# A change to a kernel

A Trainium2 kernel in raw Bass. Each change is traced through the code before it is run; then its result is given, and at the end why.

## The inputs

From the reference program:

~~~python
D_MODEL = 1024
BATCH = 1
SEQ = 256
DEPTH = 2
CHUNK = 64
MEM_LEN = 256
N_MIXERS = 2
N_A = (DEPTH + 1) // 2
N_B = DEPTH // 2
D_LRU = D_MODEL // 2
LRU_BLOCKS = 8
LRU_BLK = D_LRU // LRU_BLOCKS
CONV_WIDTH = 4
LRU_C = 8.0
FOX_HEADS = 8
FOX_HD = 64
FOX_WIDTH = FOX_HEADS * FOX_HD
Q_BLOCK = 128
XA_HEADS = 4
XA_HD = 128
XA_WIDTH = XA_HEADS * XA_HD
D_FF = 4 * D_MODEL
EPS = 1e-6
NEG_INF = -1e30
HG_HEADS = 4
HG_DIM = 128
HG_WIDTH = HG_HEADS * HG_DIM
HG_CHUNK = 64
NSA_HEADS = 8
NSA_KV_HEADS = 2
NSA_GROUP = NSA_HEADS // NSA_KV_HEADS
NSA_DIM = 64
NSA_WIDTH = NSA_HEADS * NSA_DIM
NSA_KV_WIDTH = NSA_KV_HEADS * NSA_DIM
CMP_LEN = 32
CMP_STRIDE = 16
CMP_HIDDEN = 256
SLC_LEN = 64
SLC_TOP = 16
SLC_QBLOCK = 32
WINDOW = 512
SWA_QBLOCK = 128
N_BRANCH = 3
MIX_WIDTH = HG_WIDTH + NSA_WIDTH
D_FF_2 = ((8 * D_MODEL + 3 * 256 - 1) // (3 * 256)) * 256
ROPE_THETA = 10000.0
RMS_EPS = 1e-6
NEG = -1e30
FORCED_SCORE = 1e9
IN_WIDTH = sum(IN_SPLITS)
_drawn_inputs = setup_inputs
def setup_inputs(seed=0):
    out = dict(first_inputs(seed))
    for name, value in second_inputs(seed + 1).items():
        if name != "x":
            out[name + "_2"] = value
    return out
def setup_inputs(seed=0):
    import zlib
    import numpy as np
    out = dict(_drawn_inputs(seed))
    spreads = {}
    factors = {'norm_mem': 7.459,
     'xa_q_gain': 8.0,
     'xa_k_gain': 8.0,
     'b_rgate': 31.944,
     'b_igate': 26.403,
     'fox_q_gain': 8.0,
     'fox_k_gain': 8.0,
     'hg_lb_logits_2': 28.389,
     'hg_gnorm_2': 12.535,
     'q_gain_2': 8.0,
     'k_gain_2': 8.0,
     'cmp_pe_k_2': 8.0,
     'cmp_pe_v_2': 12.547,
     'b_forget': 30.8,
     'norm_ffn_2': 6.295}
    for name, (base, spread) in spreads.items():
        noise = np.random.default_rng([zlib.crc32(name.encode()), seed]).standard_normal(out[name].shape)
        drawn = base * np.exp(spread * noise) if base else spread * noise
        out[name] = __import__('jax').numpy.asarray(drawn.astype(out[name].dtype))
    for name, factor in factors.items():
        out[name] = (out[name] * factor).astype(out[name].dtype)
    return out
~~~

## The kernel

This version passes the check below. Parts that the changes do not touch are left out, as marked.

~~~python
from contextlib import ExitStack
import concourse.bass as bass
import numpy as np
from concourse import mybir
ACT = mybir.ActivationFunctionType
ALU = mybir.AluOpType
AX = mybir.AxisListType
F32 = mybir.dt.float32
F32R = mybir.dt.float32r
U32 = mybir.dt.uint32
P = 128
T = 256
TT = T // P
D = 1024
KT = D // P
EPS = 1e-6
NEG = -1e30
BLK = 512
UNIT = 1024
NRAW = 8
NSPLIT = 4
AHEAD = NSPLIT - 1
NSLOT = 12
SLOT = 1040
MLP_BLOCKS = 4 * D // BLK
D_FF2 = 2816
FFN_HALF = BLK // 2
FFN_BLOCKS = D_FF2 // FFN_HALF
# ... lines 29 to 35 stand in the diff
               ("csin", 32), ("cadd", 2 * NCMP), ("cmul", 2 * NCMP), ("hmask", 7 * 64), ("bd", 8)):
    CONST[_n] = (_at, _w)
    _at += _w
NCONST = _at
ROWG = {}
_at = 0
for _n, _w in (("xaq0", 128), ("xak0", 128), ("xaq1", 128), ("xak1", 128), ("foxq", 64), ("foxk", 64), ("bf", 8),
# ... lines 43 to 46 left out
COLG = {}
# ... lines 48 to 59 left out
        self.bank, self.turn, self.pos, self.need = bank, turn, None, None
def program(nc, a):
    ctx = ExitStack()
    with ctx:
# ... lines 64 to 68 left out
        xn = sb("xn", [P, TT, D])
        XT = (sb("XT_hi", [P, KT, T], F32R), sb("XT_lo", [P, KT, T], F32R))
        MX = (sb("MX_hi", [P, KT, T], F32R), sb("MX_lo", [P, KT, T], F32R))
# ... lines 72 to 75 left out
        gain = sb("gain", [P, 2, D])
        hrow = sb("hrow", [P, TT, BLK])
        scr = sb("scr", [P, NSLOT * SLOT])
        const = sb("const", [P, NCONST])
# ... lines 80 to 83 left out
        small = sb("small", [P, NSMALL])
        PS = [ctx.enter_context(nc.psum_tensor(f"ps{i}", [P, BLK], F32)) for i in range(8)]
        def slot(i, w):
            return scr[:, i * SLOT:i * SLOT + w]
        def cst(name, lo=0, w=None):
            at, full = CONST[name]
            return const[:, at + lo:at + lo + (full if w is None else w)]
        def rg(name, lo=0, w=None):
            at, full = ROWG[name]
            return rowg[:, at + lo:at + lo + (full if w is None else w)]
        def cg(name, lo=0, w=None):
            at, full = COLG[name]
            return colg[:, at + lo:at + lo + (full if w is None else w)]
        ident = cst("ident")
        small_at = {}
        def sm(name, w):
            if name not in small_at:
                at = sum(v for _, v in small_at.values())
                assert at + w <= NSMALL, name
                small_at[name] = (at, w)
            at, w0 = small_at[name]
            assert w0 == w, name
            return small[:, at:at + w]
        landed = [sem(f"landed{i}") for i in range(NRAW)]
# ... lines 108 to 112 left out
        bank_free = [sem(f"bank_free{i}") for i in range(8)]
        turn_hi = sem("turn_hi")
        events = {}
        def ev(name):
            if name not in events:
                events[name] = sem("ev_" + name)
            return events[name]
# ... lines 120 to 140 left out
        fills = {}
# ... lines 142 to 165 left out
        xflat = xn[:, :, :].rearrange("p t d -> p (t d)")
# ... lines 167 to 174 left out
        def _(pe):
            def fill(name, bank):
                f = open_fill(name, bank)
                if f.turn > 1:
                    pe.wait_ge(bank_free[bank], f.turn - 1)
# ... lines 180 to 185 left out
            def read_out(name):
                pe.wait_ge(bank_free[fills[name].bank], fills[name].turn)
            def unit(src, nk, pooled=False):
                g = state["pos"]
                units.append(src)
# ... lines 191 to 197 left out
                w = src.shape[1] // nk
                hi = whi[:, g % NSPLIT, 0:nk * w].rearrange("p (k n) -> p k n", k=nk)
                lo = wlo[:, g % NSPLIT, 0:nk * w].rearrange("p (k n) -> p k n", k=nk)
                return g, hi, lo, w
# ... lines 202 to 210 left out
            def linear(names, banks, srcs, nk, lhs, k0=0, kn=None, opened=True, closed=True, behind=None):
                kn = len(srcs) * nk if kn is None else kn
                outs = [PS[fills[n].bank] if not opened else fill(n, b) for n, b in zip(names, banks)]
                for i, src in enumerate(srcs):
                    g, hi, lo, w = unit(src, nk)
                    for j in range(nk):
                        k = k0 + i * nk + j
                        for tt, name in enumerate(names):
# ... lines 219 to 221 left out
                            m = products(outs[tt][:, 0:w], xh, xl, hi[:, j], lo[:, j],
# ... lines 223 to 227 left out
            def by_feature(names, banks, srcs, pair, behind=None):
                outs = [fill(n, b) for n, b in zip(names, banks)]
                for i, src in enumerate(srcs):
                    g, hi, lo, w = unit(src, 2)
                    for j in range(2):
                        k = 2 * i + j
                        for f, name in enumerate(names):
                            at = slice(f * P, (f + 1) * P)
                            m = products(outs[f][:, 0:T], hi[:, j, at], lo[:, j, at], pair[0][:, k, :], pair[1][:, k, :],
                                         k == 0, k == KT - 1, 1 if j == 0 and f == 0 and g else None)
                            if k == KT - 1:
# ... lines 239 to 241 left out
            def by_token(groups, between, after=False):
                held = []
                for tt in range(TT):
                    n = 0
                    for names, banks, srcs, nk, lhs, opened, closed in groups:
                        kn = len(srcs) * nk
                        for i, src in enumerate(srcs):
                            if (tt, n) in between:
                                between[(tt, n)]()
                            if tt == 0:
                                held.append(unit(src, nk, after and n == 1))
                            g, hi, lo, w = held[n]
                            if i == 0 and opened:
                                fill(names[tt], banks[tt])
                            for j in range(nk):
# ... lines 257 to 260 left out
                                m = products(PS[fills[names[tt]].bank][:, 0:w], xh, xl, hi[:, j], lo[:, j],
# ... lines 262 to 268 left out
            def turn(name, bank, tiles):
                out = fill(name, bank)
                at = 0
                for t in tiles:
                    p, f = t.shape
                    m = pe.transpose(out[0:f, at:at + p], t, ident[0:p, 0:p])
                    at += P
                close(name, m)
            def turn_norm(k, tt):
                for h in range(2):
                    pe.wait_ge(ev("xn"), 4 * k + 2 * tt + h + 1)
                    turn(f"n{k}.{tt}.{h}", 6 + h, [xn[:, tt, (4 * h + j) * P:(4 * h + j + 1) * P] for j in range(4)])
# ... lines 281 to 287 left out
            def out_rows(tag, tt, lo):
                turn(f"{tag}.{tt}", 6 + tt, [xn[:, tt, lo + j * P:lo + (j + 1) * P] for j in range(4)])
# ... lines 290 to 335 left out
            pe.wait_ge(ev("ident"), 16)
# ... lines 337 to 361 left out
            def out_proj(L, w, k, first_half, late, second_half):
                names = [f"out{L}.0.0", f"out{L}.0.1"]
                first_half()
                linear(names, [0, 1], [a[w][0]], 2, tok(MX), 0, KT)
                late(0)
                linear(names, [0, 1], [a[w][1]], 2, tok(MX), 2, KT, opened=False)
# ... lines 368 to 370 left out
                linear(names, [0, 1], [a[w][2], a[w][3]], 2, tok(MX), 4, KT, opened=False)
                block_by_token(f"out{L}.1", w, 1, tok(MX), [2, 3], {(1, 3): lambda: turn_norm(k, 0)})
            def mlp(L, w_in, w_out, blocks, kts, squared, k):
                n = kts // 2
                final = blocks - 1
                def inner(j):
                    if j == 0:
                        block_by_token(f"h{L}.0", w_in, 0, tok(XT), [4, 5], after_norm(k), True)
                        return
                    behind = {1: lambda: turned_hidden(0), 2: lambda: turned_hidden(1)} if j == 1 else {}
                    by_feature([f"h{L}.{j}.{f}" for f in range(4)], [2, 3, 6, 7] if j == 1 else [4, 5, 6, 7],
                               [a[w_in][4 * j + u] for u in range(4)], XT, behind)
# ... lines 383 to 408 left out
                if squared:
                    hidden_ready(final)
                    by_token([outer_part(final, nb) for nb in range(2)], next_norm)
                    state["act"] += TT
                else:
                    hidden_ready(final - 1)
                    by_token([outer_part(j, nb) for j in (final - 1, final) for nb in range(2)],
# ... lines 416 to 421 stand in the diff
                for tt in range(TT):
                    read_out(f"u.{tt}")
                    turn(f"uT.{tt}", 6 + tt,
                         [slot(2, 1024)[:, tt * BLK + f * P:tt * BLK + (f + 1) * P] for f in range(4)])
            block_of("xq0", "w_a", 1, tok(XT), [2, 3],
                     {0: u_turned, 2: lambda: turn_norm(1, 0), 3: lambda: turn_norm(1, 1)})
            for tt in range(TT):
# ... lines 429 to 440 left out
            block_of("gate", "w_a", 2, tok(XT), [0, 1])
# ... lines 442 to 453 left out
            block_by_token("q", "w_b", 0, tok(XT), [0, 1], after_norm(3), True)
            for tt in range(TT):
                turn_norm(4, tt)
            linear(["f.0", "f.1"], [4, 5], [a["w_f"][0]], KT, tok(XT))
            block_of("k", "w_b", 1, tok(XT), [2, 3])
# ... lines 459 to 468 left out
            block_of("v", "w_b", 2, tok(XT), [2, 3])
            block_of("xq1", "w_b", 3, tok(XT), [0, 1])
# ... lines 471 to 483 left out
            def mem_values(u):
                linear(["mv1.0", "mv1.1"], [2, 3], [a["w_kv1"][4 + u]], 2, tok(MX), 2 * u, KT, opened=(u == 0))
# ... lines 486 to 495 left out
            for L in (2, 3):
# ... lines 497 to 499 left out
                block_by_token(f"hf{L}", w, 0, tok(XT), [0, 1], after_norm(k), True)
                block_of(f"hq{L}", w, 1, tok(XT), [2, 3])
# ... lines 502 to 543 left out
                def hgrn_out():
                    for tt in range(TT):
                        read_out(f"hi{L}.{tt}")
# ... lines 547 to 578 left out
                block_of(f"A{L}", w, 2, tok(XT), [0, 1], {1: lambda: level(0), 3: lambda: level(1)})
                linear([f"B{L}.0", f"B{L}.1"], [2, 3], [a[f"w_d{L}"][u] for u in range(4)], 2, tok(XT),
                       behind={1: lambda: level(2), 3: cmp_turned})
                block_of(f"nq{L}", w, 3, tok(XT), [0, 1], {0: lambda: level(3), 2: lambda: level(4)})
                block_of(f"hi{L}", w, 4, tok(XT), [2, 3], {0: lambda: level(5), 2: lambda: level(6)})
                pe.wait_ge(ev("xclo"), i + 1)
                flat = tuple(h[:, :, :, :].rearrange("p a b c -> p (a b c)") for h in HT)
                for kv in range(2):
                    def windows(k_, tt):
                        at = kv * 1024 + k_ * 32
                        return flat[0][:, at:at + P], flat[1][:, at:at + P]
                    linear([f"ch{L}.{kv}"], [kv], [a[f"w_w{L}"][4 * kv + u] for u in range(4)], 4, windows,
                           behind={1: lambda: level(7 + kv)})
                block_of(f"hg{L}", w, 5, tok(XT), [2, 3], {0: ch_turned, 1: cmp_keys, 2: cmp_values, 3: hgrn_out})
# ... lines 593 to 633 left out
                               lambda h, t: slot(3, 1024)[:, t * BLK + 128 + (h // 4) * 64:t * BLK + 192 + (h // 4) * 64],
                               [0, 1])},
                    {0: cmp_scores, 2: cmp_probs, 3: cmp_out,
                     11: lambda: [(pe.wait_ge(ev("hrow"), 2 * i + tt + 1), out_rows(f"hr{L}", tt, 0)) for tt in range(TT)]})
                out_proj(L, f"w_o{L}", k + 1, lambda: [read_out(f"hr{L}.{tt}") for tt in range(TT)],
                         lambda tt: (pe.wait_ge(ev("nrow"), 2 * i + tt + 1), out_rows(f"nr{L}", tt, 512)), f"nr{L}")
                mlp(L, f"w_m{L}", f"w_n{L}", FFN_BLOCKS, 2, False, k + 1)
# ... lines 641 to 649 stand in the diff
                sp.dma_start(raw[:, g % NRAW, 0:src.shape[1]], src).then_inc(landed[g % NRAW], 16)
            for tt in range(TT):
                for nb in range(2):
                    f = fills[f"y3.{nb}.{tt}"]
                    sp.wait_ge(bank_free[f.bank], f.turn)
                sp.dma_start(a["out"][tt * P:(tt + 1) * P, :], x[:, tt, :]).then_inc(ev("stored"), 16)
            sp.wait_ge(ev("stored"), 32)
        @block.scalar
        def _(act):
            st = {"g": 0, "hi": 0}
            def splits(n):
                while st["g"] < min(n, len(units)):
                    g = st["g"]
                    w = units[g].shape[1]
                    act.wait_ge(landed[g % NRAW], 16 * (g // NRAW + 1))
                    if g >= NSPLIT:
                        act.wait_ge(unit_used, g - NSPLIT + 1)
                    act.activation(whi[:, g % NSPLIT, 0:w], raw[:, g % NRAW, 0:w], ACT.Copy).then_inc(split_hi, 1)
                    st["g"] += 1
            def full(name):
                f = fills[name]
                splits(f.pos + AHEAD)
                act.wait_ge(bank_full[f.bank], f.turn)
                return PS[f.bank]
            def free(name, ins):
                ins.then_inc(bank_free[fills[name].bank], 1)
            def copy_out(name, dst, src=None):
                ps = full(name)
                free(name, act.activation(dst, ps[:, :] if src is None else src(ps), ACT.Copy))
            def hi(name, dst, n=4, w=P):
                ps = full(name)
                src = ps[:, 0:n * w].rearrange("p (k t) -> p k t", k=n)
                act.activation(dst, src, ACT.Copy).then_inc(turn_hi, 1)
            def norm_hi(k, tt, pair):
                for h in range(2):
                    hi(f"n{k}.{tt}.{h}", pair[0][:, 4 * h:4 * h + 4, tt * P:(tt + 1) * P])
            def squares(tt, h, src):
                act.activation(xn[:, tt, h * BLK:(h + 1) * BLK], src[:, h * BLK:(h + 1) * BLK], ACT.Square,
                               accum_out=sm("ssq", 4)[:, 2 * tt + h:2 * tt + h + 1]).then_inc(ev("ssq"), 1)
            def soft(tags, between):
                steps = steps_of(tags)
                base = cnt["s"]
                def exps(n):
# ... lines 693 to 696 left out
                    for j in range(nh):
                        c = tt * H + h0 + j
                        src = (masked(tag, n) if causal else PS[fills[f"{tag}.s{i}"].bank])[:, j * klen:(j + 1) * klen]
                        kw = {"scale": sm("cq", 16)[:, c:c + 1]} if scaled else {}
                        m = act.activation(probs(tag, n)[:, j * klen:(j + 1) * klen], src, ACT.Exp,
# ... lines 702 to 705 left out
                    else:
                        free(f"{tag}.s{i}", m)
                exps(0)
                for n in range(len(steps)):
# ... lines 710 to 714 left out
                    copy_out(f"{tag}.t{i}", turned(tag, n))
                cnt["s"] += len(steps)
            cnt = {"s": 0, "hid": 0, "hid_sq": 0}
            def mem_turned(i, which):
                for tt in range(TT):
                    copy_out(f"{('xqT', 'mkT')[which]}{i}.{tt}",
                             memT(i, which).rearrange("p (h t) -> p h t", h=4)[:, :, tt * P:(tt + 1) * P],
                             lambda ps: ps[:, :].rearrange("p (h t) -> p h t", h=4))
            def mlp_side(L, blocks, kts, squared):
                for tt in range(TT):
                    ps = full(f"h{L}.0.{tt}")
                    if squared:
                        free(f"h{L}.0.{tt}", act.activation(hrow[:, tt, :], ps[:, :], ACT.Relu))
                    else:
                        act.activation(hrow[:, tt, 256:512], ps[:, 0:256], ACT.Tanh, scale=0.5).then_inc(ev("tanh"), 1)
                for tt in range(TT):
                    hi(f"ht{L}.0.{tt}", HT[0][:, 0, 0:kts, tt * P:(tt + 1) * P], kts)
                flat = hrow[:, :, :].rearrange("p a b -> p (a b)")
                for j in range(1, blocks):
                    for f in range(4 if squared else 2):
                        ps = full(f"h{L}.{j}.{f}")
# ... lines 736 to 738 left out
                        if squared:
                            free(f"h{L}.{j}.{f}", act.activation(dst, ps[:, 0:T], ACT.Relu))
                        else:
                            act.activation(dst, ps[:, 0:T], ACT.Tanh, scale=0.5).then_inc(ev("tanh"), 1)
# ... lines 743 to 745 left out
                    else:
                        for f in (2, 3):
                            act.wait_ge(bank_free[fills[f"h{L}.{j}.{f}"].bank], fills[f"h{L}.{j}.{f}"].turn)
                    at = 0 if squared else 2 * T
                    act.activation(HT[0][:, j % 2, 0:kts, :].rearrange("p f t -> p (f t)"),
                                   flat[:, at:at + kts * T], ACT.Copy).then_inc(turn_hi, 1)
                cnt["hid"] += blocks - 1
                cnt["hid_sq"] += blocks - 1 if squared else 0
            for tt in range(TT):
# ... lines 755 to 761 stand in the diff
            for tt in range(TT):
                copy_out(f"u.{tt}", slot(2, 1024)[:, tt * BLK:(tt + 1) * BLK])
            for tt in range(TT):
                act.wait_ge(ev("memin"), 32)
                act.wait_ge(bank_full[fills["n0.1.1"].bank], fills["n0.1.1"].turn)
                for h in range(2):
                    squares(tt, h, slot(tt, 1024))
            act.dma_start(const[:, P:], a["const"][:, P:]).then_inc(ev("tables"), 16)
            act.dma_start(w2c[:, :, :, :, :].rearrange("p a b c d -> p (a b c d)"), a["w2c"]).then_inc(ev("tables"), 16)
            for tt in range(TT):
                copy_out(f"uT.{tt}", slot(7, 1024).rearrange("p (f t) -> p f t", f=4)[:, :, tt * P:(tt + 1) * P],
                         lambda ps: ps[:, :].rearrange("p (f t) -> p f t", f=4))
            for tt in range(TT):
                norm_hi(1, tt, MX)
            act.wait_ge(ev("lamz"), 1)
            act.activation(sm("z4", 4), sm("z4", 4), ACT.Exp, scale=-1.0).then_inc(ev("lamexp"), 1)
            for tt in range(TT):
                copy_out(f"xq0.{tt}", slot(3, 1024)[:, tt * BLK:(tt + 1) * BLK])
            for tt in range(TT):
                copy_out(f"mk0.{tt}", slot(5, 1024)[:, tt * BLK:(tt + 1) * BLK])
            act.wait_ge(ev("lru_c"), 1)
            for g, dst in ((0, 1), (1, 2)):
                for half in range(2):
                    ps = full(f"rg{g}.{half}")
                    for j in range(2):
                        f = 2 * half + j
                        m = act.activation(slot(dst, 1024)[:, f * T:(f + 1) * T], ps[:, j * T:(j + 1) * T], ACT.Tanh,
                                           bias=sm("hb", 8)[:, 4 * g + f:4 * g + f + 1], scale=0.5)
                    free(f"rg{g}.{half}", m)
            splits(fills["gate.0"].pos)
            act.wait_ge(ev("rgate"), 1)
            for f in range(4):
                at = slice(f * T, (f + 1) * T)
                act.activation(slot(11, 1024)[:, at], slot(1, 1024)[:, at], ACT.Tanh, scale=sm("lh", 4)[:, f:f + 1])
            act.wait_ge(ev("gated_in"), 1)
            for f in range(4):
                at = slice(f * T, (f + 1) * T)
                m = act.activation(slot(2, 1024)[:, at], slot(1, 1024)[:, at], ACT.Exp, scale=sm("lc", 4)[:, f:f + 1])
            m.then_inc(ev("decay"), 1)
            for tt in range(TT):
                copy_out(f"gate.{tt}", slot(4, 1024)[:, tt * BLK:(tt + 1) * BLK])
            act.wait_ge(ev("b2"), 1)
            act.activation(slot(8, 1024), slot(8, 1024), ACT.Sqrt, scale=-1.0).then_inc(ev("bsq"), 1)
            for tt in range(TT):
                copy_out(f"gateT.{tt}", slot(10, 1024).rearrange("p (f t) -> p f t", f=4)[:, :, tt * P:(tt + 1) * P],
                         lambda ps: ps[:, :].rearrange("p (f t) -> p f t", f=4))
            for tt in range(TT):
                copy_out(f"mv0.{tt}", slot(6, 1024)[:, tt * BLK:(tt + 1) * BLK])
# ... lines 810 to 814 left out
            act.activation(MX[0][:, 0:4, :].rearrange("p f t -> p (f t)"), slot(7, 1024), ACT.Copy).then_inc(ev("yhi"), 1)
            soft(["ma0"], {})
            for tt in range(TT):
                hi(f"mo0.{tt}", MX[0][:, 4:8, tt * P:(tt + 1) * P])
            def norm_x(rows, lastturn, k):
                for tt in range(TT):
                    for nb in range(2):
                        f = fills[f"{rows}.{nb}.{tt}"]
                        splits(fills[f"{rows}.1.1"].pos + AHEAD if tt else f.pos + AHEAD)
                        act.wait_ge(bank_free[f.bank], f.turn)
# ... lines 825 to 828 left out
                    norm_hi(k, tt, XT)
# ... lines 830 to 837 left out
            for tt in range(TT):
                copy_out(f"q.{tt}", slot(0, 1024)[:, tt * BLK:(tt + 1) * BLK])
            for tt in range(TT):
                norm_hi(4, tt, MX)
            splits(fills["f.1"].pos + AHEAD)
            act.wait_ge(ev("absf"), 1)
            act.activation(sm("lz", 16), sm("lz", 16), ACT.Exp, scale=-1.0).then_inc(ev("expf"), 1)
            for n, s in (("k", 1), ("mk1", 5), ("v", 2), ("xq1", 3)):
                for tt in range(TT):
                    copy_out(f"{n}.{tt}", slot(s, 1024)[:, tt * BLK:(tt + 1) * BLK])
            for n, s in (("fq", 8), ("fk", 10)):
                dst = scr[:, s * SLOT:s * SLOT + 2048].rearrange("p (h t) -> p h t", h=8)
                for tt in range(TT):
                    for half in range(2):
                        copy_out(f"{n}T.{tt}.{half}", dst[0:65, 4 * half:4 * half + 4, tt * P:(tt + 1) * P],
                                 lambda ps: ps[0:65, :].rearrange("p (h t) -> p h t", h=4))
            def mem_rows_in():
                for tt in range(TT):
                    copy_out(f"mv1.{tt}", slot(6, 1024)[:, tt * BLK:(tt + 1) * BLK])
                mem_turned(1, 1)
            soft(["fa", "ma1"], {2: lambda: mem_turned(1, 0), 5: mem_rows_in,
                                 9: lambda: [hi(f"fo.{tt}", MX[0][:, 0:4, tt * P:(tt + 1) * P]) for tt in range(TT)]})
            for tt in range(TT):
                hi(f"mo1.{tt}", MX[0][:, 4:8, tt * P:(tt + 1) * P])
            norm_x("out1", "mo1.1", 5)
            mlp_side(1, MLP_BLOCKS, 4, True)
            for L in (2, 3):
# ... lines 865 to 867 left out
                if L == 3:
                    act.wait_ge(ev("lbd"), 1)
                    act.activation(sm("A4", 4), sm("A4", 4), ACT.Tanh, scale=0.5).then_inc(ev("lbt"), 1)
                for n, s in ((f"hf{L}", 0), (f"hq{L}", 1)):
                    for tt in range(TT):
                        copy_out(f"{n}.{tt}", slot(s, 1024)[:, tt * BLK:(tt + 1) * BLK])
                for tt in range(TT):
                    ps = full(f"hf{L}T.{tt}")
                    free(f"hf{L}T.{tt}", act.activation(
                        slot(7, 1024).rearrange("p (f t) -> p f t", f=4)[:, :, tt * P:(tt + 1) * P],
                        ps[:, :].rearrange("p (f t) -> p f t", f=4), ACT.Tanh, scale=0.5))
                for tt in range(TT):
                    ps = full(f"hq{L}T.{tt}")
                    act.activation(slot(8, 1024).rearrange("p (f t) -> p f t", f=4)[:, :, tt * P:(tt + 1) * P],
                                   ps[:, :].rearrange("p (f t) -> p f t", f=4), ACT.Tanh, scale=0.5).then_inc(ev("hqt"), 1)
                def rows_in(n, s, w=BLK):
                    for tt in range(TT):
                        copy_out(f"{n}{L}.{tt}", slot(s, 1024)[:, tt * BLK:tt * BLK + w], lambda ps: ps[:, 0:w])
# ... lines 886 to 888 left out
                act.wait_ge(bank_free[f.bank], f.turn)
                act.activation(sm("ng", 48).rearrange("p (t c) -> p t c", t=2),
                               slot(3, 1024).rearrange("p (t c) -> p t c", t=2)[:, :, 256:280], ACT.Tanh,
                               scale=0.5).then_inc(ev("ngt"), 1)
                ps = full(f"cT{L}")
                src = ps[:, :].rearrange("p (a b two) -> p a b two", a=4, two=2)
                kk = pairs_.rearrange("p (kv g t) -> p kv g t", kv=2, g=2)
                for par in range(2):
                    for g in range(2):
                        dst = kk[par * 64:(par + 1) * 64, :, g, :].rearrange("p kv (t c) -> p kv t c", t=2)
                        m = act.activation(dst, src[g * 64:(g + 1) * 64, :, :, par].rearrange(
                            "p (kv t) c -> p kv t c", kv=2), ACT.Copy)
                free(f"cT{L}", m)
# ... lines 902 to 904 left out
                act.activation(flat[:, :, 0:608], windows_.rearrange("p (kv c) -> p kv c", kv=2),
                               ACT.Copy).then_inc(ev("xchi"), 1)
                rows_in("hi", 5)
                for kv in range(2):
                    ps = full(f"ch{L}.{kv}")
                    act.activation(chid[0:2 * NCMP, kv * 256:(kv + 1) * 256], ps[0:2 * NCMP, 0:256], ACT.Tanh,
                                   scale=0.5).then_inc(ev("cht"), 1)
                copy_out(f"chT{L}", sm("chT", 4 * 2 * NCMP).rearrange("p (j n) -> p j n", j=4),
                         lambda ps: ps[:, :].rearrange("p (j n) -> p j n", j=4)[:, :, 0:2 * NCMP])
                copy_out(f"kc{L}", sm("kc", 64)[0:2 * NCMP, :], lambda ps: ps[0:2 * NCMP, 0:64])
                for tt in range(TT):
                    ps = full(f"hg{L}.{tt}")
                    act.activation(slot(6, 1024)[:, tt * BLK:(tt + 1) * BLK], ps[:, :], ACT.Tanh,
                                   scale=0.5).then_inc(ev("hgt"), 1)
                qT = scr[:, 7 * SLOT:7 * SLOT + 2048].rearrange("p (h t) -> p h t", h=8)
                kT = slot(11, 1024).rearrange("p (h t) -> p h t", h=4)
                for tt in range(TT):
                    for g in range(3):
                        dst = qT[0:64, 4 * g:4 * g + 4] if g < 2 else kT[0:64]
                        copy_out(f"zT{L}.{tt}.{g}", dst[:, :, tt * P:(tt + 1) * P],
                                 lambda ps: ps[0:64, :].rearrange("p (h t) -> p h t", h=4))
                copy_out(f"kcT{L}", sm("kcT", 2 * NCMP)[0:64, :], lambda ps: ps[0:64, 0:2 * NCMP])
# ... lines 927 to 930 left out
                soft([f"sl{L}", f"sw{L}"],
                     {0: cmp_exps,
                      2: lambda: [copy_out(f"cpT{L}.{tt}", cpT(tt)[0:8 * NCMP, :], lambda ps: ps[0:8 * NCMP, 0:P])
                                  for tt in range(TT)],
                      11: lambda: [hi(f"hr{L}.{tt}", MX[0][:, 0:4, tt * P:(tt + 1) * P]) for tt in range(TT)]})
                for tt in range(TT):
                    hi(f"nr{L}.{tt}", MX[0][:, 4:8, tt * P:(tt + 1) * P])
                norm_x(f"out{L}", f"nr{L}.1", k + 1)
                mlp_side(L, FFN_BLOCKS, 2, False)
            splits(len(units))
        @block.gpsimd
# ... lines 942 to 948 stand in the diff
                chain(pool, "p_chain", pool.tensor_scalar(src, src, 1.0 / width, EPS, ALU.mult, ALU.add))
                m = pool.tensor_tensor(src, src, powc[0:src.shape[0], 0:n], ALU.pow)
                if event:
                    m.then_inc(ev(event), 1)
                else:
                    chain(pool, "p_chain", m)
            def norm(k):
                for tt in range(TT):
                    s0, s1 = sm("ssq", 4)[:, 2 * tt:2 * tt + 1], sm("ssq", 4)[:, 2 * tt + 1:2 * tt + 2]
                    pool.wait_ge(ev("ssq"), 4 * k + 2 * tt + 1)
                    chain(pool, "p_chain", pool.tensor_scalar(s0, s0, 1.0 / D, EPS, ALU.mult, ALU.add))
                    pool.wait_ge(ev("ssq"), 4 * k + 2 * tt + 2)
                    chain(pool, "p_chain", pool.tensor_scalar(s1, s1, 1.0 / D, s0, ALU.mult, ALU.add))
                    pool.tensor_tensor(s1, s1, powc[:, 0:1], ALU.pow).then_inc(ev("rstd"), 1)
                    if tt == 0 and k in NORMS_OF_X[1:]:
                        g = pool_units[NORMS_OF_X.index(k) - 1]
                        w = units[g].shape[1]
# ... lines 966 to 972 stand in the diff
                    load_gain(k + 2)
            def squares(src, groups, hd, wait):
                wait()
                pool.tensor_tensor(hrow[:, :, :].rearrange("p a b -> p (a b)")[:, 0:2 * groups * hd], src, src,
                                   ALU.mult).then_inc(ev("sq"), 1)
            def stat(name, n, hd, k):
                pool.wait_ge(ev("hsum"), k + 1)
                rstd(sm(name, n), n, hd, "hrstd")
            def taken(name):
                pool.wait_ge(bank_free[fills[name].bank], fills[name].turn)
# ... lines 983 to 989 stand in the diff
            pool.wait_ge(ev("params"), 16 * 3)
            def headnorm(src, n, hd, name, k, waits):
                squares(src, n // 2, hd, waits)
                stat(name, n, hd, k)
            def scale_rows(dst, src, r, g):
                n, d = src.shape[1], src.shape[2]
                chain(pool, "p_chain", pool.tensor_tensor(dst, src, bc(r, 2, d), ALU.mult))
# ... lines 997 to 1039 left out
            for L in (2, 3):
# ... lines 1041 to 1049 left out
                def square_rows(src, dst):
                    pool.tensor_tensor(dst, src, src, ALU.mult).then_inc(ev("sq"), 1)
# ... lines 1052 to 1125 left out
                pool.tensor_tensor(kr[0:n30, 0:32], kr[0:n30, 0:32], kt_[0:n30, 0:32], ALU.subtract)
# ... lines 1127 to 1140 left out
        def _(dve):
            st = {"g": 0, "hi": 0}
            def splits(n):
                while st["g"] < min(n, len(units)):
                    g = st["g"]
                    st["g"] += 1
# ... lines 1147 to 1150 left out
                    dve.tensor_tensor(wlo[:, g % NSPLIT, 0:w], raw[:, g % NRAW, 0:w],
                                      whi[:, g % NSPLIT, 0:w].bitcast(F32), ALU.subtract).then_inc(split_lo, 1)
            def full(name, further=NSPLIT):
                f = fills[name]
                splits(min(f.pos + AHEAD, f.need + further))
                dve.wait_ge(bank_full[f.bank], f.turn)
                return PS[f.bank]
            def free(name, ins, wait=False):
                ins.then_inc(bank_free[fills[name].bank], 1)
                if wait:
                    dve.wait_ge(bank_free[fills[name].bank], fills[name].turn)
            def lo(name, pair, sl, n=4, further=NSPLIT):
                st["hi"] += 1
                ps = full(name, further)
                dve.wait_ge(turn_hi, st["hi"])
                src = ps[:, 0:n * P].rearrange("p (k t) -> p k t", k=n)
# ... lines 1167 to 1173 stand in the diff
                                             gain[:, k % 2, at], ALU.mult, ALU.mult).then_inc(ev("xn"), 1)
            def norm_lo(k, tt, pair, further=NSPLIT):
                for h in range(2):
                    lo(f"n{k}.{tt}.{h}", pair, lambda t: t[:, 4 * h:4 * h + 4, tt * P:(tt + 1) * P], 4, further)
            def residual(rows, tt, further=NSPLIT):
                for nb in range(2):
                    name = f"{rows}.{nb}.{tt}"
                    ps = full(name, further)
                    free(name, dve.tensor_tensor(x[:, tt, nb * BLK:(nb + 1) * BLK], ps[:, :],
                                                 x[:, tt, nb * BLK:(nb + 1) * BLK], ALU.add))
            def norm_x(rows, k):
                residual(rows, 0, 1)
                norm_rows(k, 0, x[:, 0, :])
                norm_lo(k, 0, XT, 1)
# ... lines 1188 to 1190 left out
                norm_lo(k, 1, XT)
            def hsums(dst, src, after=None):
                if after:
                    splits(fills[after].pos + AHEAD)
                st["hs"] = st.get("hs", 0) + 1
                dve.wait_ge(ev("sq"), st["hs"])
                dve.tensor_reduce(dst, src, AX.X, ALU.add).then_inc(ev("hsum"), 1)
            def hq(n, hd):
                return hrow[:, :, :].rearrange("p a b -> p (a b)")[:, 0:n * hd].rearrange("p (n d) -> p n d", d=hd)
            def soft(tags, between):
                steps = steps_of(tags)
                base = cnt["p"]
                for n, (tag, i, tt, h0, nh, klen, which) in enumerate(steps):
                    H, causal, scaled = ATTENTION[tag]
                    ps = full(f"{tag}.s{i}")
                    c = tt * H + h0
                    mx = sm("mx", 16)[:, c:c + nh]
                    if causal:
# ... lines 1209 to 1215 left out
                        free(f"{tag}.s{i}", m, True)
# ... lines 1217 to 1228 left out
            def weights_of(tags, tag, tt, base, gate=None):
# ... lines 1230 to 1234 left out
                else:
                    f = fills[f"{tag}.s{steps[last][1]}"]
                    dve.wait_ge(bank_free[f.bank], f.turn)
# ... lines 1238 to 1245 left out
            def rows_out(tags, tag, tt, base, dst):
                H = ATTENTION[tag][0]
                ps = full(f"{tag}.o{tt}")
                r = weights_of(tags, tag, tt, base)
                free(f"{tag}.o{tt}", dve.tensor_tensor(dst.rearrange("p (h d) -> p h d", h=H),
# ... lines 1251 to 1255 left out
            def mlp_side(L, blocks, kts, squared, acts):
                def silu(g2, dst, gate, up, gate_bank, up_bank):
# ... lines 1258 to 1262 left out
                    else:
                        free(gate_bank, m, True)
                    free(up_bank, dve.scalar_tensor_tensor(dst, g2, 0.5, up, ALU.mult, ALU.mult))
                if not squared:
                    for tt in range(TT):
                        name = f"h{L}.0.{tt}"
                        ps = full(name)
# ... lines 1270 to 1273 left out
                for j in range(1, blocks):
                    if not squared:
                        if j > 1:
                            dve.wait_ge(ev("hid"), acts["hid"] + j - 1)
                        for f in range(2):
                            gate, up = full(f"h{L}.{j}.{f}"), full(f"h{L}.{j}.{2 + f}")
                            silu(flat[:, f * T:(f + 1) * T], flat[:, (2 + f) * T:(3 + f) * T], gate[:, 0:T], up[:, 0:T],
                                 f"h{L}.{j}.{f}", f"h{L}.{j}.{2 + f}")
                        for f in range(2):
                            dve.wait_ge(bank_free[fills[f"h{L}.{j}.{2 + f}"].bank], fills[f"h{L}.{j}.{2 + f}"].turn)
                    splits(fills[f"h{L}.{j}.3"].pos + AHEAD)
                    st["hi"] += 1
                    dve.wait_ge(turn_hi, st["hi"])
                    at = 0 if squared else 2 * T
                    dve.tensor_tensor(HT[1][:, j % 2, 0:kts, :].rearrange("p f t -> p (f t)"), flat[:, at:at + kts * T],
                                      HT[0][:, j % 2, 0:kts, :].rearrange("p f t -> p (f t)").bitcast(F32),
                                      ALU.subtract).then_inc(ev("hid"), 1)
                acts["hid"] += blocks - 1
            def log1p(dst, z, w, t):
                chain(dve, "v_chain", dve.tensor_scalar(t, z, 2.0, None, ALU.add))
                chain(dve, "v_chain", dve.reciprocal(t, t))
                chain(dve, "v_chain", dve.tensor_tensor(w, z, t, ALU.mult))
                chain(dve, "v_chain", dve.tensor_tensor(t, w, w, ALU.mult))
                chain(dve, "v_chain", dve.tensor_scalar(dst, t, 1.0 / 15, None, ALU.mult))
                for n in (13, 11, 9, 7, 5, 3):
                    chain(dve, "v_chain", dve.scalar_tensor_tensor(dst, dst, 1.0 / n, t, ALU.add, ALU.mult))
                chain(dve, "v_chain", dve.scalar_tensor_tensor(dst, dst, 1.0, w, ALU.add, ALU.mult))
# ... lines 1301 to 1307 stand in the diff
            dve.wait_ge(ev("params"), 16 * 3)
            lam = cg("lam")
            z, w4, t4, l4 = sm("z4", 4), sm("w4", 4), sm("t4", 4), sm("l4", 4)
            step(dve.tensor_scalar(z, lam, -1.0, None, ALU.mult))
            dve.tensor_tensor(z, z, lam, ALU.max).then_inc(ev("lamz"), 1)
            for tt in range(TT):
                norm_lo(1, tt, MX)
# ... lines 1315 to 1317 left out
            for tt in range(TT):
                dve.wait_ge(bank_free[fills[f"uT.{tt}"].bank], fills[f"uT.{tt}"].turn)
# ... lines 1320 to 1346 left out
            for g in range(2):
                for half in range(2):
                    nm = fills[f"rg{g}.{half}"]
                    splits(nm.pos + AHEAD)
                    dve.wait_ge(bank_free[nm.bank], nm.turn)
# ... lines 1352 to 1364 left out
            for tt in range(TT):
                splits(fills[f"gateT.{tt}"].pos + AHEAD)
                dve.wait_ge(bank_free[fills[f"gateT.{tt}"].bank], fills[f"gateT.{tt}"].turn)
# ... lines 1368 to 1381 left out
            dve.tensor_tensor(MX[1][:, 0:4, :].rearrange("p f t -> p (f t)"), om,
                              MX[0][:, 0:4, :].rearrange("p f t -> p (f t)").bitcast(F32), ALU.subtract).then_inc(ev("ylo"), 1)
            soft(["ma0"], {})
            for tt in range(TT):
                rows_out(["ma0"], "ma0", tt, 0, xn[:, tt, 512:1024])
# ... lines 1387 to 1394 left out
            for tt in range(TT):
                norm_lo(4, tt, MX)
            dve.wait_ge(ev("tables"), 32)
            fz, lz, lf = sm("fz", 16), sm("lz", 16), sm("lf", 16)
            for tt in range(TT):
                ps = full(f"f.{tt}")
                free(f"f.{tt}", dve.tensor_tensor(fz[:, 8 * tt:8 * tt + 8], ps[:, 0:8], rg("bf"), ALU.add))
            dve.wait_ge(bank_free[fills["f.1"].bank], fills["f.1"].turn)
# ... lines 1403 to 1408 left out
            dve.tensor_tensor(lf, t16, lf, ALU.subtract).then_inc(ev("logf"), 1)
            ka = slot(7, 1040).rearrange("p (n d) -> p n d", d=65)
            ps = full("c")
            free("c", dve.tensor_scalar(ka[:, :, 64], ps[:, 0:16], -1.0, None, ALU.mult))
# ... lines 1413 to 1415 left out
            soft(x1, {1: lambda: hsums(sm("cqm", 8), hq(8, P)),
                      3: lambda: (hsums(sm("rk8", 8), hq(8, P)), rows_out(x1, "fa", 0, base, xn[:, 0, 0:512])),
                      5: lambda: mem_scale(1),
                      8: lambda: rows_out(x1, "fa", 1, base, xn[:, 1, 0:512]),
                      9: lambda: [lo(f"fo.{tt}", MX, lambda t: t[:, 0:4, tt * P:(tt + 1) * P]) for tt in range(TT)]})
            for tt in range(TT):
                rows_out(x1, "ma1", tt, base, xn[:, tt, 512:1024])
# ... lines 1423 to 1426 left out
            for L in (2, 3):
# ... lines 1428 to 1434 left out
                else:
                    dve.tensor_tensor(A4, cg("lb", 4, 4), cg("lb", 0, 4), ALU.subtract).then_inc(ev("lbd"), 1)
# ... lines 1437 to 1441 left out
                for tt in range(TT):
                    splits(fills[f"hf{L}T.{tt}"].pos + AHEAD)
                    dve.wait_ge(bank_free[fills[f"hf{L}T.{tt}"].bank], fills[f"hf{L}T.{tt}"].turn)
# ... lines 1445 to 1454 left out
                for tt in range(TT):
                    ps = full(f"hq{L}T.{tt}")
# ... lines 1457 to 1459 left out
                    free(f"hq{L}T.{tt}", dve.tensor_tensor(q, ps[:, :].rearrange("p (f t) -> p f t", f=4), q, ALU.mult))
                dve.wait_ge(bank_free[fills[f"hq{L}T.1"].bank], fills[f"hq{L}T.1"].turn)
                AT = slot(10, 1024).rearrange("p (g q) -> p g q", g=8)
                def take(l):
                    if l == 0:
                        for tt in range(TT):
                            ps = full(f"lev{L}.0.{tt}")
                            free(f"lev{L}.0.{tt}", dve.tensor_tensor(
                                AT[:, 4 * tt:4 * tt + 4, :], ps[:, :].rearrange("p (h q) -> p h q", h=4),
                                bc(ident, 1, 4), ALU.mult))
                        return
                    ps = full(f"lev{L}.{l}")
                    f = fills[f"lev{L}.{l - 1}" if l > 1 else f"lev{L}.0.1"]
                    dve.wait_ge(bank_free[f.bank], f.turn)
                    if l == LEVELS:
                        free(f"lev{L}.{l}", dve.tensor_copy(slot(11, 512), ps[:, :]))
# ... lines 1476 to 1481 left out
                    free(f"lev{L}.{l}", dve.copy_predicated(out, msk, data))
                for l in range(1, LEVELS + 1):
# ... lines 1484 to 1494 left out
                    if l == 6:
# ... lines 1496 to 1498 left out
                        dve.tensor_tensor(fl[1], windows_.rearrange("p (kv c) -> p kv c", kv=2),
                                          fl[0].bitcast(F32), ALU.subtract).then_inc(ev("xclo"), 1)
# ... lines 1501 to 1504 left out
                def ch_silu(kv):
                    ps = full(f"ch{L}.{kv}")
# ... lines 1507 to 1509 left out
                    free(f"ch{L}.{kv}", dve.tensor_tensor(c_, ps[0:n30, 0:256], c_, ALU.mult))
# ... lines 1511 to 1524 left out
                dve.tensor_tensor(Zr[:, :, :, 0:32], Zr[:, :, :, 0:32], tmp, ALU.subtract).then_inc(ev("ropeD"), 1)
                splits(fills[f"chT{L}"].pos + AHEAD)
                dve.wait_ge(bank_free[fills[f"chT{L}"].bank], fills[f"chT{L}"].turn)
# ... lines 1528 to 1534 left out
                for tt in range(TT):
                    ps = full(f"hg{L}.{tt}")
# ... lines 1537 to 1539 left out
                    free(f"hg{L}.{tt}", dve.tensor_tensor(g_, ps[:, :], g_, ALU.mult))
                dve.wait_ge(ev("ngt"), i + 1)
                step(dve.tensor_scalar(sm("ng", 48), sm("ng", 48), 0.5, 0.5, ALU.mult, ALU.add))
                for tt in range(TT):
                    ps = full(f"ho{L}.{tt}")
                    free(f"ho{L}.{tt}", dve.tensor_copy(slot(9, 1024)[:, tt * BLK:(tt + 1) * BLK], ps[:, :]))
                n120 = 8 * NCMP
                ps = full(f"vc{L}")
                free(f"vc{L}", dve.tensor_tensor(cvals()[0:n120, :].rearrange("p (h d) -> p h d", h=8),
                                                 bc(ps[0:n120, 0:64], 1, 8), bc(cst("bd")[0:n120, :], 2, 64), ALU.mult))
                def cmp_scores():
                    for tt in range(TT):
                        ps = full(f"cs{L}.{tt}")
                        cp = sm(f"cp{tt}", n120)
                        cv = cp.rearrange("p (h n) -> p h n", h=8)
                        free(f"cs{L}.{tt}", dve.tensor_tensor(cv, ps[:, 0:n120].rearrange("p (h n) -> p h n", h=8),
# ... lines 1556 to 1558 left out
                        step(dve.tensor_tensor(cv, cv, bc(m8, 2, NCMP), ALU.subtract))
                        dve.tensor_tensor(cv, cv, bc(sm("cq", 16)[:, 8 * tt:8 * tt + 8], 2, NCMP), ALU.mult).then_inc(ev("cd"), 1)
                ng = sm("ng", 48).rearrange("p (t h b) -> p t h b", t=2, b=3)
                def hgrn_rows():
                    for tt in range(TT):
                        dve.wait_ge(ev("hon"), 2 * i + tt + 1)
                        dve.tensor_tensor(xn[:, tt, 0:512], slot(9, 1024)[:, tt * BLK:(tt + 1) * BLK],
# ... lines 1566 to 1578 left out
                def branch(b, tt):
                    tag = tags[b - 1]
                    ps = full(f"{tag}.o{tt}")
                    r = weights_of(tags, tag, tt, base, ng[:, tt, :, b])
                    dst = xn[:, tt, 512:1024]
                    t_ = dst if b == 1 else hrow[:, tt, :]
                    free(f"{tag}.o{tt}", dve.tensor_tensor(t_.rearrange("p (h d) -> p h d", h=8),
                                                           ps[:, :].rearrange("p (h d) -> p h d", h=8),
                                                           bc(r, 2, 64), ALU.mult), True)
                    if b == 1:
                        ps = full(f"co{L}.{tt}")
                        free(f"co{L}.{tt}", dve.tensor_tensor(dst, ps[:, :], dst, ALU.add), True)
# ... lines 1591 to 1609 left out
def _constants():
    c = np.zeros((P, NCONST), np.float32)
    def put(name, v):
        at, w = CONST[name]
        v = np.asarray(v, np.float32).reshape(len(v), -1)
        c[:v.shape[0], at:at + w] = v
    s, t = np.arange(P)[:, None], np.arange(P)[None, :]
    put("ident", s == t)
# ... lines 1618 to 1641 left out
def kernel(**inputs):
# ... lines 1643 to 1648 left out
    arr = {"x": v["x"][0], "mem": v["mem"][0], "const": _constants()}
    arr["gains"] = cat([v["norm_mix"][0:1], v["norm_mem"][0:1], v["norm_mlp"][0:1], v["norm_mix"][1:2], v["norm_mem"][1:2],
# ... lines 1651 to 1678 left out
    arr["w_f"] = wb[:, 1536:1544].reshape(1, KT, P, 8).transpose(0, 2, 1, 3).reshape(1, P, KT * 8)
# ... lines 1680 to 1701 left out
~~~

## The check

Each version is built for the chip and then run in the instruction-level simulator with its race detector on. The run must end, and the outputs must be finite and agree with the reference within bounds. A version can fail by a data race, a semaphore race, a deadlock, NaN or inf, wrong values, a read of memory that it has not written, or a refusal by the build. The simulator fills memory that was never written with NaN and refuses most reads of bytes that still belong to an earlier tile.

## Change 1, to the kernel above

~~~diff
--- before.py
+++ after.py
@@ -29,7 +29,7 @@
 NCMP = (T - 32) // 16 + 1
 LEVELS = 8
 NORMS_OF_X = (0, 2, 3, 5, 6, 7, 8, 9)
-NSMALL = 1130
+NSMALL = 1130 + P + KT
 CONST = {}
 _at = 0
 for _n, _w in (("ident", 128), ("mask", 256), ("tri", 128), ("ones", 128), ("cos", 64), ("sin", 64), ("ccos", 32),
@@ -416,6 +416,8 @@
                              {(0, 2): lambda: hidden_ready(final), **next_norm})
                 state["hid"] += final
             state["act"] = state["hid"] = 0
+            pe.wait_ge(ev("grow"), 16)
+            turn("gcol", 5, [sm("grow", P)[0:KT, :]])
             turn_norm(0, 0)
             block_by_token("u", "w_a", 0, tok(XT), [0, 1], after_norm(0))
             def u_turned():
@@ -641,9 +643,9 @@
         @block.sync
         def _(sp):
             sp.dma_start(x[:, 0, :], a["x"][0:P, :]).then_inc(ev("xin0"), 16)
-            sp.dma_start(ident, a["const"][:, 0:P]).then_inc(ev("ident"), 16)
             for g, src in enumerate(units):
                 if g == 1:
+                    sp.dma_start(ident, a["const"][:, 0:P]).then_inc(ev("ident"), 16)
                     sp.dma_start(x[:, 1, :], a["x"][P:T, :]).then_inc(ev("xin1"), 16)
                 if g >= NRAW:
                     sp.wait_ge(*lo_done[g - NRAW])
@@ -755,7 +757,16 @@
                 act.wait_ge(ev(f"xin{tt}"), 16)
                 for h in range(2):
                     squares(tt, h, x[:, tt, :])
-                norm_hi(0, tt, XT)
+                if tt == 0:
+                    copy_out("gcol", sm("gcol", KT), lambda ps: ps[:, 0:KT])
+                    act.wait_ge(bank_free[fills["gcol"].bank], fills["gcol"].turn)
+                for h in range(2):
+                    ps = full(f"n0.{tt}.{h}")
+                    for j in range(4):
+                        k = 4 * h + j
+                        m = act.activation(XT[0][:, k, tt * P:(tt + 1) * P], ps[:, j * P:(j + 1) * P], ACT.Copy,
+                                           scale=sm("gcol", KT)[:, k:k + 1])
+                    m.then_inc(turn_hi, 1)
             act.dma_start(colg[:, :], a["colg"]).then_inc(ev("params"), 16)
             act.dma_start(slot(8, 1024), a["wgate"]).then_inc(ev("params"), 16)
             act.dma_start(rowg[:, :], a["rowg"].partition_broadcast(P)).then_inc(ev("params"), 16)
@@ -942,7 +953,7 @@
         def _(pool):
             pool.memset(powc[:, :], -0.5).then_inc(ev("powc"), 1)
             def load_gain(k):
-                if k >= 2:
+                if k > 2:
                     pool.wait_ge(ev("xn"), 4 * (k - 1))
                 pool.dma_start(gain[:, k % 2, :], a["gains"][k, :].partition_broadcast(P)).then_inc(ev(f"gain{k % 2}"), 16)
             def rstd(src, n, width, event=None):
@@ -966,7 +977,8 @@
                         pool.wait_ge(split_hi, g + 1)
                         pool.tensor_tensor(wlo[:, g % NSPLIT, 0:w], raw[:, g % NRAW, 0:w],
                                            whi[:, g % NSPLIT, 0:w].bitcast(F32), ALU.subtract).then_inc(pool_lo, 1)
-                    if k == 0 and tt == 0:
+                    if k == 0 and tt == 1:
+                        pool.wait_ge(landed[2], 16)
                         load_memory(0)
                         load_gain(1)
                 if k + 2 < 10:
@@ -983,7 +995,7 @@
             def load_memory(s):
                 for tt in range(TT):
                     pool.dma_start(slot(s + tt, 1024), a["mem"][tt * P:(tt + 1) * P, :]).then_inc(ev("memin"), 16)
-            load_gain(0)
+            pool.dma_start(sm("grow", P)[0:KT, :], a["gains"][0, :].rearrange("(k p) -> k p", p=P)).then_inc(ev("grow"), 16)
             pool.wait_ge(ev("powc"), 1)
             norm(0)
             norm(1)
@@ -1167,7 +1179,13 @@
                 free(name, dve.tensor_tensor(sl(pair[1]), src, sl(pair[0]).bitcast(F32), ALU.subtract))
             def norm_rows(k, tt, src):
                 dve.wait_ge(ev("rstd"), 2 * k + tt + 1)
-                dve.wait_ge(ev(f"gain{k % 2}"), 16 * (k // 2 + 1))
+                if k == 0:
+                    for h in range(2):
+                        at = slice(h * BLK, (h + 1) * BLK)
+                        dve.tensor_scalar(xn[:, tt, at], src[:, at], sm("ssq", 4)[:, 2 * tt + 1:2 * tt + 2], None,
+                                          ALU.mult).then_inc(ev("xn"), 1)
+                    return
+                dve.wait_ge(ev(f"gain{k % 2}"), 16 * ((k + 1) // 2))
                 for h in range(2):
                     at = slice(h * BLK, (h + 1) * BLK)
                     dve.scalar_tensor_tensor(xn[:, tt, at], src[:, at], sm("ssq", 4)[:, 2 * tt + 1:2 * tt + 2],
@@ -1301,7 +1319,17 @@
                 chain(dve, "v_chain", dve.tensor_scalar(dst, dst, 2.0, None, ALU.mult))
             for tt in range(TT):
                 norm_rows(0, tt, x[:, tt, :])
-                norm_lo(0, tt, XT)
+                dve.wait_ge(bank_free[fills["gcol"].bank], fills["gcol"].turn)
+                for h in range(2):
+                    st["hi"] += 1
+                    name = f"n0.{tt}.{h}"
+                    ps = full(name)
+                    dve.wait_ge(turn_hi, st["hi"])
+                    for j in range(4):
+                        k, at = 4 * h + j, slice(tt * P, (tt + 1) * P)
+                        m = dve.scalar_tensor_tensor(XT[1][:, k, at], ps[:, j * P:(j + 1) * P], sm("gcol", KT)[:, k:k + 1],
+                                                     XT[0][:, k, at].bitcast(F32), ALU.mult, ALU.subtract)
+                    free(name, m)
             splits(fills["u.1"].pos + AHEAD)
             for tt in range(TT):
                 norm_rows(1, tt, slot(tt, 1024))
~~~

### Trace

**Step 1. The hunks in order.**
- `NSMALL` grows by `P + KT` = 136 columns of `small`.
- PE waits `grow` ≥ 16 and adds `turn("gcol", 5, ...)` in bank 5.
- SP moves the `ident` DMA behind unit 0.
- ACT copies `gcol` out and scales each 128-column piece of the norm 0 transposes while writing `XT[0]`.
- `load_gain` waits only for k > 2.
- Pool moves `load_memory(0)` and `load_gain(1)` from tt 0 to tt 1, behind `landed[2]` ≥ 16.
- `load_gain(0)` becomes a DMA into `grow`.
- `norm_rows` drops the gain for k = 0, and the gain wait becomes `16 * ((k + 1) // 2)`.
- DVE writes `XT[1]` with eight `scalar_tensor_tensor` per token tile.

**Step 2. Space and names in `small`.** `sm("grow", P)` takes 128 columns and `sm("gcol", KT)` takes 8, exactly the 136 added, so the assert `at + w <= NSMALL` gains as much room as it uses. Each name has one width everywhere. Growth is 544 bytes a partition. Several allocations are left out, so no SBUF total can be formed; a small build risk stays.

**Step 3. Who writes `grow`, and is the transpose legal?** Pool's DMA puts `gains[0]` as [8, 128] into partitions 0 to 7, contiguous rows of 512 bytes, raising `grow` by 16. PE waits 16 first. In `turn`, p = 8 and f = 128: `pe.transpose(out[0:128, 0:8], t, ident[0:8, 0:8])`. Entry [p, k] of the result is gain[k·128 + p], which is what column k must hold for feature chunk k. `pe.wait_ge(ev("ident"), 16)` stands before this point on PE. SP reaches the `ident` DMA at g == 1 without any wait, because only g ≥ 8 waits. That order holds.

**Step 4. Does the new fill upset bank 5's turns?** `fill` opens a turn, and when the turn exceeds 1 it waits `bank_free[bank]` for turn − 1. `gcol` becomes bank 5's first turn, and later users such as `h{L}` or `f.1` move up by one, since consumers look up `fills[name].turn`. The turn must be freed exactly once: `copy_out` does that through `free`. DVE only waits and frees nothing. The body of `open_fill` is left out; the printed uses go through the names.

**Step 5. Can ACT stall PE?** ACT runs squares of tile 0, giving `ssq` 1 and 2, then `full("gcol")`. That first splits units, by the same expression already used for `n0.0.0`, and raw loads 0 to 7 need nobody. PE's `gcol` needs only `ident` and `grow`. Pool issues `grow`, then norm(0) takes `ssq` 1 and 2 and posts `rstd` 1. DVE then writes `xn` halves, raising `xn` to 1 and 2; PE turns `n0.0.0` and `n0.0.1`. ACT proceeds to tile 1, supplying `ssq` 3 and 4, and Pool posts `rstd` 2 before the new `landed[2]` wait. No cycle appears.

**Step 6. Is `gcol` complete before its readers?** ACT reads back what it just wrote as a scale pointer, a case where the Trainium skill's vector engine page warns of a stale read on the same engine, even for a ScalarE accumulator output used as the next scale. The line `act.wait_ge(bank_free[fills["gcol"].bank], fills["gcol"].turn)` waits on the copy's own completion, so this closes. DVE has the identical wait before its first use. Nothing rewrites `gcol` afterwards.

**Step 7. Are four unsignalled writes safe?** ACT issues j = 0 to 3 and only the last raises `turn_hi`. DVE then reads all four pieces of `XT[0]` and the bank. The skill's PSUM page describes the ScalarE and VectorE queues as strict FIFO and engine-attached updates as firing on completion, so the last completion covers the earlier pieces. The passing `rg` loop signals likewise. On DVE, `free(name, m)` follows the fourth write, covering `XT[1]` and the bank. ACT's reads of that bank precede DVE's through `turn_hi`, so there is no bank collision either. `turn_hi` gets one count per half, four in all for norm 0, matching the four `st["hi"] += 1`; later counts stay aligned.

**Step 8. Values and operands.** ACT writes round(ps·g) into F32R. DVE computes `(ps * g) - hi`, with one PSUM tensor, one [128, 1] SBUF scalar and one SBUF tensor, all starting at partition 0. hi + lo equals x·rstd·gain as before. For tt = 1, h = 1, j = 3, k = 7 and the target is `XT[..][:, 7, 128:256]`, in bounds. Is a pointer scale lawful with `ACT.Copy`? The scalar engine page gives scale as an immediate or a [128, 1] pointer; the tables page notes special Copy operand handling without detail. The affine exists for Copy, and no printed line forbids the pointer.

**Step 9. Gain buffers.** Slot 0 now receives k = 2, 4, 6, 8, raising `gain0` to 16, 32, 48, 64. Waits for those k give (k + 1)//2 = 1, 2, 3, 4. Slot 1 receives 1, 3, 5, 7, 9, with waits 1 to 5. Dropping the wait for `load_gain(2)` is sound: norm 0 returns early and no longer reads `gain`. `load_gain(3)` still waits `xn` ≥ 8, the end of norm 1; norm 0 still gives `xn` four counts.

**Step 10. The moved memory load and `landed[2]`.** Loads into slots 0 and 1 raise `memin` to 32. ACT waits 32, and DVE's norm 1 rows follow through `ssq` and `rstd`. `landed[2]` reaches 16 with unit 2; unit 10 adds 16 only after `lo_done[2]`, hence after unit 2 has been consumed, so two such DMAs are never in flight together. A late Pool sees 32 and passes rightly. Nothing before reads those slots.

**Step 11. Reuse of `xn` and `ssq`.** Memory squares overwrite `xn` and `ssq` after `bank_full` of `n0.1.1`. That turn follows `xn` ≥ 4, so DVE's reads of `ssq` and PE's reads of `xn` are finished. The new `tensor_scalar` keeps one `xn` count per half.

**Step 12. Weighing.** No fault followed from any traced place. The riskiest new access is the `gcol` scale pointer, read on ACT right after ACT writes it; the wait on `bank_free` of `gcol`'s bank closes it. Residual risk is a build refusal over space or over a pointer scale with Copy. The forecast is that the version passes.

Verdict before the run: it passes the check (chance of passing: 88 in 100).

### Result

The version passed the check. It also gave the right result on a Trainium2 chip.

## Why change 1 passed

A near version failed with a data race:

~~~text
RaceCondition: Single-core race (core 0)
READ(small) without proper synchronization with prior op WRITE(small) which is Activation instruction #4, but this READ is only synchronized with Activation instructions through #2.
Prior Instruction I-9726 : ACT Activation wait:S[bank_full5]>=1 out=[dt.float32@small_set+602:[[1266, 128], [1, 8]]] in=[dt.float32@ps5_set:[[512, 128], [1, 8]], 0, 1, 0] func=ActivationFunctionType.Copy  update:S[bank_free5]++1
[cut]
~~~

From that version to this one:

~~~diff
--- before.py
+++ after.py
@@ -760,4 +760,5 @@
                 if tt == 0:
                     copy_out("gcol", sm("gcol", KT), lambda ps: ps[:, 0:KT])
+                    act.wait_ge(bank_free[fills["gcol"].bank], fills["gcol"].turn)
                 for h in range(2):
                     ps = full(f"n0.{tt}.{h}")
~~~

The easiest break was on ACT. `copy_out("gcol", sm("gcol", KT), ...)` writes eight columns of `small`, and the next activations read them as `scale=sm("gcol", KT)[:, k:k + 1]`. The line that holds is `act.wait_ge(bank_free[fills["gcol"].bank], fills["gcol"].turn)`: `free` puts the `bank_free` increment on the copy itself, so the wait means that the copy has completed.

The near version lacked only that line. Its message names a READ of `small` against a Copy activation that writes `[1, 8]` per partition from `ps5_set` and updates `bank_free5`: the `gcol` copy. The reader's instruction is cut from the message. It is likely ACT's first scaled activation, because DVE has its own wait on the same semaphore in the change. "Only synchronized with Activation instructions through #2" is likely the path from tile 0's two squares through `ssq`, `rstd`, `xn` and `bank_full`, which does not include #4.

The deciding rule follows from the message and the repair, which adds a wait on ACT alone: queue order on ACT does not order a read behind an earlier write. The Trainium skill's vector engine page agrees, reporting a ScalarE accumulator output read stale as the next op's `scale`. The near version on a chip: not run.

The trace in hindsight. Step 6 decided it: it asked whether ACT could read back its own copy as a scale pointer and closed this with the exact line that the near version lacked. The recounted gain waits, 1 to 4 for even k and 1 to 5 for odd k, agree with the code, as do the four `turn_hi` counts for norm 0. The result settles the two doubts of step 12: the build accepted the 136 columns added to `small`, and a pointer scale with `ACT.Copy`. Step 4 rested in part on the left-out `open_fill`, and its claim of bank 5's first turn on left-out PE lines; `wait:S[bank_full5]>=1` in the near version's message supports turn 1.

To carry over. When a ScalarE instruction's output becomes a `[128, 1]` scale of the next instructions on the same engine, check for a wait that covers the writer's completion or an explicit drain, since queue order alone does not order that read.
